# Activation transposes moved off the tensor engine to 32×32 vector-engine block transposes plus SBUF-to-SBUF DMAs, with timed rests in the cooperative task stream

A Trainium2 kernel in Tile, reviewed for correctness before it was run.

## The reference

~~~python
import jax
import jax.numpy as jnp
from jax import lax
import numpy as np
D_MODEL = 2048
BATCH = 1
SEQ = 256
DEPTH = 2
CHUNK = 64
N_MEM = 256
N_BRANCH = 4
BRANCH_WIDTH = D_MODEL // 4
HEAD_DIM = 128
N_HEADS = BRANCH_WIDTH // HEAD_DIM
IDX_HEADS = 8
IDX_DIM = 64
TOPK_MAX = 256
Q_BLOCK = 128
ROPE_BASE = 10000.0
EPS = 1e-6
W = BRANCH_WIDTH
SPLIT_SIZES = (W, W, W, W, IDX_HEADS * IDX_DIM, IDX_DIM, IDX_HEADS,
               W, W, W, W,
               W, W, W, W,
               W, W,
               N_BRANCH * D_MODEL)
IN_WIDTH = sum(SPLIT_SIZES)
kernel_name = 'hybrid_dsa_retnet_hgrn2_gated_block'
def rms_norm(x, g):
    xf = x.astype(jnp.float32)
    y = xf * lax.rsqrt(jnp.mean(xf * xf, axis=-1, keepdims=True) + EPS)
    return (y * g.astype(jnp.float32)).astype(x.dtype)
def head_rms_norm(t, g):
    tf = t.astype(jnp.float32)
    y = tf * lax.rsqrt(jnp.mean(tf * tf, axis=-1, keepdims=True) + EPS)
    return (y * g.astype(jnp.float32)).astype(t.dtype)
def split_cols(u):
    parts = []
    off = 0
    for n in SPLIT_SIZES:
        parts.append(u[..., off:off + n])
        off += n
    return parts
def rope_tables(seq):
    inv = ROPE_BASE ** (-jnp.arange(0, HEAD_DIM, 2, dtype=jnp.float32) / HEAD_DIM)
    ang = jnp.arange(seq, dtype=jnp.float32)[:, None] * inv[None, :]
    return jnp.cos(ang), jnp.sin(ang)
def rope(t, cos, sin):
    half = HEAD_DIM // 2
    t1 = t[..., :half].astype(jnp.float32)
    t2 = t[..., half:].astype(jnp.float32)
    c, s = cos[:, None, :], sin[:, None, :]
    return jnp.concatenate([t1 * c - t2 * s, t1 * s + t2 * c], axis=-1).astype(t.dtype)
def sparse_index_attention(q, k, v, qi, ki, wi):
    B, S, H, Dh = q.shape
    n_sel = min(TOPK_MAX, S // 4)
    nb = S // Q_BLOCK
    key_chunk = jnp.arange(S) // CHUNK
    def to_blocks(t):
        return jnp.moveaxis(t.reshape(B, nb, Q_BLOCK, *t.shape[2:]), 1, 0)
    def block(args):
        start, qb, qib, wib = args
        q_chunk = (start + jnp.arange(Q_BLOCK)) // CHUNK
        visible = key_chunk[None, :] <= q_chunk[:, None]
        rel = jax.nn.relu(jnp.einsum('bqhd,bsd->bqhs', qib, ki).astype(jnp.float32) * IDX_DIM ** -0.5)
        score = jnp.einsum('bqh,bqhs->bqs', wib.astype(jnp.float32) * IDX_HEADS ** -0.5, rel)
        score = jnp.where(visible[None], score, -jnp.inf)
        _, sel = lax.top_k(score, n_sel)
        sel_ok = key_chunk[sel] <= q_chunk[None, :, None]
        ks = jax.vmap(lambda kk, ii: kk[ii])(k, sel)
        vs = jax.vmap(lambda vv, ii: vv[ii])(v, sel)
        logits = jnp.einsum('bqhd,bqkhd->bhqk', qb, ks).astype(jnp.float32) * HEAD_DIM ** -0.5
        logits = jnp.where(sel_ok[:, None], logits, -jnp.inf)
        p = jax.nn.softmax(logits, axis=-1).astype(vs.dtype)
        return jnp.einsum('bhqk,bqkhd->bqhd', p, vs)
    starts = jnp.arange(nb) * Q_BLOCK
    out = lax.map(block, (starts, to_blocks(q), to_blocks(qi), to_blocks(wi)))
    return jnp.moveaxis(out, 0, 1).reshape(B, S, H, Dh)
def retention(q, k, v):
    B, S, H, d = q.shape
    nc = S // CHUNK
    q = q.astype(jnp.float32).reshape(B, nc, CHUNK, H, d)
    k = k.astype(jnp.float32).reshape(B, nc, CHUNK, H, d)
    v = v.astype(jnp.float32).reshape(B, nc, CHUNK, H, d)
    log_g = jnp.log1p(-jnp.exp2(-5.0 - jnp.arange(H, dtype=jnp.float32)))
    pos = jnp.arange(CHUNK, dtype=jnp.float32)
    intra = jnp.exp(log_g[:, None, None] * jnp.abs(pos[:, None] - pos[None, :]))
    s = jnp.einsum('bnchd,bnehd->bnhce', q, k) * intra
    o_intra = jnp.einsum('bnhce,bnehd->bnchd', s, v)
    k_dec = k * jnp.exp(log_g[None, :] * (CHUNK - 1 - pos)[:, None])[:, :, None]
    kv = jnp.einsum('bnehd,bnehv->nbhdv', k_dec, v)
    chunk_decay = jnp.exp(log_g * CHUNK)[None, :, None, None]
    def step(state, kv_n):
        return chunk_decay * state + kv_n, state
    _, s_prev = lax.scan(step, jnp.zeros_like(kv[0]), kv)
    q_dec = q * jnp.exp(log_g[None, :] * (pos + 1.0)[:, None])[:, :, None]
    o_inter = jnp.einsum('bnchd,nbhdv->bnchv', q_dec, s_prev)
    return (o_intra + o_inter).reshape(B, S, H, d)
def hgrn2(f, i, q):
    B, S, H, d = q.shape
    nc = S // CHUNK
    f = f.astype(jnp.float32).reshape(B, nc, CHUNK, H, d)
    i = i.astype(jnp.float32).reshape(B, nc, CHUNK, H, d)
    q = q.astype(jnp.float32).reshape(B, nc, CHUNK, H, d)
    kin = 1.0 - f
    def tmaj(t):
        return jnp.moveaxis(t, 2, 0)
    def step(state, inp):
        f_t, k_t, i_t, q_t = inp
        state = f_t[..., None] * state + k_t[..., None] * i_t[..., None, :]
        return state, jnp.einsum('bnhd,bnhdv->bnhv', q_t, state)
    s0 = jnp.zeros((B, nc, H, d, d), jnp.float32)
    s_local, o_intra = lax.scan(step, s0, (tmaj(f), tmaj(kin), tmaj(i), tmaj(q)))
    o_intra = jnp.moveaxis(o_intra, 0, 2)
    cum = jnp.cumsum(jnp.log(f), axis=2)
    chunk_decay = jnp.exp(cum[:, :, -1])
    def cstep(state, inp):
        dec, sl = inp
        return dec[..., None] * state + sl, state
    _, s_prev = lax.scan(cstep, jnp.zeros((B, H, d, d), jnp.float32),
                         (jnp.moveaxis(chunk_decay, 1, 0), jnp.moveaxis(s_local, 1, 0)))
    o_inter = jnp.einsum('bnchd,nbhdv->bnchv', q * jnp.exp(cum), s_prev)
    return (o_intra + o_inter).reshape(B, S, H, d)
def memory_attention(q, mk, mv):
    logits = jnp.einsum('bshd,bmhd->bhsm', q, mk).astype(jnp.float32) * HEAD_DIM ** -0.5
    p = jax.nn.softmax(logits, axis=-1).astype(mv.dtype)
    return jnp.einsum('bhsm,bmhd->bshd', p, mv)
def hybrid_layer(x, mem, norm_g, w_in, qk_g, ret_g, hgrn_g, lb, w_mem_kv, w_branch, w_out, cos, sin):
    B, S, _ = x.shape
    dt = x.dtype
    h = rms_norm(x, norm_g)
    u = h @ w_in
    (a_q, a_k, a_v, a_z, a_qi, a_ki, a_wi,
     b_q, b_k, b_v, b_z,
     c_f, c_i, c_q, c_z,
     m_q, m_z, gates) = split_cols(u)
    def heads(t):
        return t.reshape(t.shape[0], t.shape[1], N_HEADS, HEAD_DIM)
    y_a = sparse_index_attention(head_rms_norm(heads(a_q), qk_g[0]), head_rms_norm(heads(a_k), qk_g[1]),
                                 heads(a_v), a_qi.reshape(B, S, IDX_HEADS, IDX_DIM), a_ki, a_wi)
    y_b = retention(rope(heads(b_q), cos, sin), rope(heads(b_k), cos, sin) * HEAD_DIM ** -0.5, heads(b_v))
    y_b = head_rms_norm(y_b, ret_g)
    f = lb + (1.0 - lb) * jax.nn.sigmoid(heads(c_f).astype(jnp.float32))
    y_c = head_rms_norm(hgrn2(f, heads(c_i), heads(c_q)), hgrn_g)
    mkv = mem @ w_mem_kv
    m_k, m_v = mkv[..., :W], mkv[..., W:]
    y_m = memory_attention(head_rms_norm(heads(m_q), qk_g[2]), head_rms_norm(heads(m_k), qk_g[3]), heads(m_v))
    gate_all = gates.reshape(B, S, N_BRANCH, D_MODEL)
    merged = jnp.zeros_like(x)
    for n, (y, z) in enumerate(((y_a, a_z), (y_b, b_z), (y_c, c_z), (y_m, m_z))):
        branch = y.reshape(B, S, W).astype(dt) * jax.nn.silu(z)
        merged = merged + jax.nn.sigmoid(gate_all[:, :, n]) * (branch @ w_branch[n])
    return x + merged @ w_out
def setup_inputs(seed: int = 0) -> dict:
    key = jax.random.key(seed)
    ks = jax.random.split(key, 12)
    x = jax.random.normal(ks[0], (BATCH, SEQ, D_MODEL), jnp.float32)
    mem = jax.random.normal(ks[1], (BATCH, N_MEM, D_MODEL), jnp.float32)
    norm_g = 1.0 + 0.02 * jax.random.normal(ks[2], (DEPTH, D_MODEL), jnp.float32)
    w_in = jax.random.normal(ks[3], (DEPTH, D_MODEL, IN_WIDTH), jnp.float32) * D_MODEL ** -0.5
    qk_norm_g = 1.0 + 0.02 * jax.random.normal(ks[4], (DEPTH, 4, HEAD_DIM), jnp.float32)
    ret_norm_g = 1.0 + 0.02 * jax.random.normal(ks[5], (DEPTH, N_HEADS, HEAD_DIM), jnp.float32)
    hgrn_norm_g = 1.0 + 0.02 * jax.random.normal(ks[6], (DEPTH, N_HEADS, HEAD_DIM), jnp.float32)
    lb_logits = 0.5 * jax.random.normal(ks[7], (DEPTH, N_HEADS, HEAD_DIM), jnp.float32)
    w_mem_kv = jax.random.normal(ks[8], (DEPTH, D_MODEL, 2 * W), jnp.float32) * D_MODEL ** -0.5
    w_branch = jax.random.normal(ks[9], (DEPTH, N_BRANCH, W, D_MODEL), jnp.float32) * W ** -0.5
    w_out = jax.random.normal(ks[10], (DEPTH, D_MODEL, D_MODEL), jnp.float32) * D_MODEL ** -0.5
    return {'x': x, 'mem': mem, 'norm_g': norm_g, 'w_in': w_in, 'qk_norm_g': qk_norm_g,
            'ret_norm_g': ret_norm_g, 'hgrn_norm_g': hgrn_norm_g, 'lb_logits': lb_logits,
            'w_mem_kv': w_mem_kv, 'w_branch': w_branch, 'w_out': w_out}
def reference(x, mem, norm_g, w_in, qk_norm_g, ret_norm_g, hgrn_norm_g, lb_logits, w_mem_kv, w_branch, w_out):
    seq = x.shape[1]
    p = jax.nn.softmax(lb_logits.astype(jnp.float32), axis=0)
    lower_bounds = jnp.cumsum(p, axis=0) - p[0:1]
    cos, sin = rope_tables(seq)
    for l in range(DEPTH):
        x = hybrid_layer(x, mem, norm_g[l], w_in[l], qk_norm_g[l], ret_norm_g[l], hgrn_norm_g[l],
                         lower_bounds[l], w_mem_kv[l], w_branch[l], w_out[l], cos, sin)
    return x
_drawn_inputs = setup_inputs
def setup_inputs(seed=0):
    import zlib
    import numpy as np
    out = dict(_drawn_inputs(seed))
    spreads = {}
    factors = {'qk_norm_g': 8.0, 'ret_norm_g': 5.241, 'hgrn_norm_g': 5.611}
    for name, (base, spread) in spreads.items():
        noise = np.random.default_rng([zlib.crc32(name.encode()), seed]).standard_normal(out[name].shape)
        drawn = base * np.exp(spread * noise) if base else spread * noise
        out[name] = jnp.asarray(drawn.astype(out[name].dtype))
    for name, factor in factors.items():
        out[name] = (out[name] * factor).astype(out[name].dtype)
    return out
~~~

## The kernel before

This version passed the check below.

~~~python
from collections import deque
from contextlib import ExitStack
import numpy as np
import concourse.bass as bass
import concourse.tile as tile
from concourse import mybir
from concourse._compat import with_exitstack
F32 = mybir.dt.float32
F32R = mybir.dt.float32r
U8 = mybir.dt.uint8
AF = mybir.ActivationFunctionType
OP = mybir.AluOpType
AX = mybir.AxisListType
DM, S, L, W, NH, HD, CH = 2048, 256, 2, 512, 4, 128, 64
NIH, NID, TOPK = 8, 64, 64
EPS = 1e-6
ISQ = HD ** -0.5
NEG, TAKEN, BETWEEN = -3.0e38, -3.3e38, -3.1e38
O_AQ, O_AK, O_AV, O_AZ, O_QI, O_KI = 0, 512, 1024, 1536, 2048, 2560
O_BQ, O_BK, O_BV, O_BZ = 2632, 3144, 3656, 4168
O_CF, O_CI, O_CQ, O_CZ = 4680, 5192, 5704, 6216
O_MQ, O_MZ, O_G = 6728, 7240, 7752
INW = O_G + 4 * DM
BR_ORDER = (2, 0, 1, 3)
CHUNKS = (
    [(O_CF, 512), (O_CQ, 512), (O_CI, 512), (O_CZ, 512)]
    + [(O_QI, 256), (O_QI + 256, 328), (O_AQ, 512), (O_AK, 512), (O_AV, 512), (O_AZ, 512)]
    + [(O_BQ, 512), (O_BK, 512), (O_BV, 512), (O_BZ, 512), (O_MQ, 512), (O_MZ, 512)]
    + [(O_G + n * DM + d * 512, 512) for d in range(4) for n in BR_ORDER]
)
CHUNK_AT, _o = {}, 0
for _c, _n in CHUNKS:
    CHUNK_AT[_c] = _o
    _o += DM * _n
assert _o == DM * INW
C_ID, C_D, C_COS, C_SIN, C_LEV = 0, 128, 128 + 1536, 128 + 1536 + 256, 128 + 1536 + 512
LEVELS = [1, 2, 4, 8, 16, 32, 64]
C_END = C_LEV + 64 * len(LEVELS)
def shape_constants():
    c = np.zeros((128, C_END), np.float32)
    c[:, C_ID:C_ID + 128] = np.eye(128, dtype=np.float32)
    log_g = np.log1p(-np.exp2(-5.0 - np.arange(NH)))
    t = np.arange(S)
    dist = np.abs(t[None, :] - t[:, None])
    seen = (t[:, None] // CH) <= (t[None, :] // CH)
    dec = np.where(seen[:, None, :], np.exp(log_g[None, :, None] * dist[:, None, :]), 0.0) * ISQ
    c[:, C_D:C_D + 1024] = dec[:128].reshape(128, 1024)
    c[:, C_D + 1024:C_D + 1536] = dec[128:, :, 128:].reshape(128, 512)
    inv = np.float32(10000.0) ** (-np.arange(0, HD, 2, dtype=np.float32) / np.float32(HD))
    ang = t.astype(np.float32)[:, None] * inv[None, :]
    cos, sin = np.cos(ang), np.sin(ang)
    for i in range(2):
        r = slice(128 * i, 128 * i + 128)
        c[:, C_COS + 128 * i:C_COS + 128 * i + 128] = np.concatenate([cos[r], cos[r]], 1)
        c[:, C_SIN + 128 * i:C_SIN + 128 * i + 128] = np.concatenate([-sin[r], sin[r]], 1)
    s = np.arange(128)
    for i, h in enumerate(LEVELS):
        b = np.arange(64) // h
        c[:, C_LEV + 64 * i:C_LEV + 64 * i + 64] = (
            (s[:, None] // (2 * h) == b[None, :]) & ((s[:, None] // h) % 2 == 0))
    return c
class Task:
    def __init__(self, steps):
        self.steps, self.done, self.value = steps, False, None
    def step(self):
        try:
            return next(self.steps) is not BLOCKED
        except StopIteration as e:
            self.done, self.value = True, e.value
            return True
BLOCKED = object()
MEM_ORDER = (
    ((0, 0), (1, 0), (0, 1), (1, 1), (0, 2), (0, 3), (1, 2), (1, 3)),
    ((0, 0), (0, 1), (0, 2), (0, 3), (1, 0), (1, 1), (1, 2), (1, 3)),
)
GEN, HL, RAW = 18, 4, 4
class Stream:
    def __init__(self):
        self.loaded = self.cut = self.used = 0
        self.raw, self.parts, self.tasks = deque(), deque(), []
    def add(self, steps):
        t = Task(steps)
        self.tasks.append(t)
        return t
    def pump(self):
        for t in list(self.tasks):
            moved = t.step()
            if t.done:
                self.tasks.remove(t)
            if moved:
                return True
        return False
    def finish(self, t):
        while not t.done:
            moved = t.step()
            if t.done:
                self.tasks.remove(t)
            elif not moved:
                ahead = self.tasks[:self.tasks.index(t)]
                assert any(u.step() for u in ahead)
                self.tasks = [u for u in self.tasks if not u.done]
        return t.value
def gemm_plan(wmem, win, wbr, wout):
    p = []
    def add(src, off, n, nb=4):
        p.extend((src, off + b * 512 * n, n) for b in range(nb))
    for l in range(L):
        p.extend((wmem, (2 * l + i) * DM * 512 + b * 512 * 512, 512) for i, b in MEM_ORDER[l])
    for l in range(L):
        for c, n in CHUNKS[:16]:
            add(win, l * DM * INW + CHUNK_AT[c], n)
        for d in range(4):
            for n in BR_ORDER:
                add(win, l * DM * INW + CHUNK_AT[O_G + n * DM + d * 512], 512)
                add(wbr, ((l * 4 + n) * 4 + d) * W * 512, 512, 1)
        for c in range(4):
            add(wout, (l * 4 + c) * DM * 512, 512)
    return p
def wait_for(box, key):
    while key not in box:
        yield BLOCKED
    return box[key]
@with_exitstack
def trunk(ctx: ExitStack, tc: tile.TileContext, x, xt, memt, ng, qkg, hg, lbl, win, wmem, wbr, wout,
          cf, out):
    nc = tc.nc
    te, ve, ac, po, sy = nc.tensor, nc.vector, nc.scalar, nc.gpsimd, nc.sync
    cst = ctx.enter_context(tc.tile_pool(name="cst", bufs=1))
    wpool = ctx.enter_context(tc.tile_pool(name="wpool", bufs=HL))
    gen = ctx.enter_context(tc.tile_pool(name="gen", bufs=GEN))
    xtp = ctx.enter_context(tc.tile_pool(name="xtp", bufs=8))
    sml = ctx.enter_context(tc.tile_pool(name="sml", bufs=24))
    psg = ctx.enter_context(tc.tile_pool(name="psg", bufs=2, space=bass.MemoryType.PSUM))
    psb = ctx.enter_context(tc.tile_pool(name="psb", bufs=2, space=bass.MemoryType.PSUM))
    def G(shape, name, dt=F32):
        return gen.tile(shape, dt, tag="g", name=name)
    def SM(n, name):
        return sml.tile([128, n], F32, tag="s", name=name)
    def PB(name):
        return psb.tile([128, 1024], F32, tag="pb", name=name)
    def dram(t, off, pitch, n):
        return bass.AP(tensor=t.tensor, offset=t.offset + off, ap=[[pitch, 128], [1, n]])
    xs = cst.tile([128, 2, DM], F32, name="xs")
    csb = cst.tile([128, C_END], F32, name="csb")
    msb = cst.tile([128, len(LEVELS) * 512], U8, name="msb")
    ngs = cst.tile([128, L, 16], F32, name="ngs")
    qks = cst.tile([128, L, 4], F32, name="qks")
    hgs = cst.tile([128, 2, W], F32, name="hgs")
    lbs = cst.tile([128, L, NH], F32, name="lbs")
    nhalf = cst.tile([128, 1], F32, name="nhalf")
    ident = csb[:, C_ID:C_ID + 128]
    ve.memset(nhalf, -0.5)
    plan = gemm_plan(wmem, win, wbr, wout)
    stream = Stream()
    def load(fine=False):
        src, off, n = plan[stream.loaded]
        raw = wpool.tile([128, 4, n], F32, tag="raw", name="raw", bufs=RAW)
        stream.loaded += 1
        stream.raw.append((raw, n))
        def part(a, b):
            sy.dma_start(raw[:, a:b, :].rearrange("p k n -> p (k n)"), dram(src, off + a * n, 4 * n, (b - a) * n))
        if fine:
            return part
        part(0, 4)
    def split_weights(fine=False):
        raw, n = stream.raw[0]
        j = stream.cut % 2
        hi = wpool.tile([128, 2, n], F32R, tag="hi", name="whi")
        lo = wpool.tile([128, 2, n], F32R, tag="lo", name="wlo")
        for a, b in [(0, 1), (1, 2)] if fine else [(0, 2)]:
            r = raw[:, 2 * j + a:2 * j + b, :]
            ac.copy(hi[:, a:b, :], r)
            ve.tensor_sub(lo[:, a:b, :], r, hi[:, a:b, :].bitcast(F32))
        stream.parts.append((hi, lo))
        stream.cut += 1
        if j:
            stream.raw.popleft()
            if stream.loaded < len(plan):
                load()
    def gemms(lhs, outs, n, names, tail=False, order=None, then=None):
        tiles = [psg.tile([128, 2, 512], F32, tag="pg", name=name) for name in names]
        nb = len(lhs)
        for o, b in order or [(o, b) for o in range(len(outs)) for b in range(nb)]:
            if isinstance(lhs[b], Task):
                lhs[b] = stream.finish(lhs[b])
            ah, al = lhs[b]
            ps, (src, off) = tiles[o], outs[o]
            assert plan[stream.used // 2] == (src, off + b * 512 * n, n)
            for j in range(2):
                wh, wl = stream.parts.popleft()
                steps = [(k, t) for k in range(2) for t in range(2)]
                if tail and b == nb - 1 and j:
                    steps.sort(key=lambda kt: kt[1])
                for k, t in steps:
                    c = slice(t * 128, t * 128 + 128)
                    first, last = b == 0 and j == 0 and k == 0, b == nb - 1 and j == 1 and k == 1
                    te.matmul(ps[:, t, :n], ah[:, 2 * j + k, c], wh[:, k, :], start=first, stop=False)
                    te.matmul(ps[:, t, :n], ah[:, 2 * j + k, c], wl[:, k, :], start=False, stop=False)
                    te.matmul(ps[:, t, :n], al[:, 2 * j + k, c], wh[:, k, :], start=False, stop=last)
                stream.used += 1
                stream.pump()
                if stream.cut < 2 * len(plan):
                    split_weights()
            if then and b == nb - 1:
                then[o](ps)
        return tiles
    def gemm(lhs, src, off, n, name, tail=False):
        return gemms(lhs, [(src, off)], n, [name], tail)[0]
    def split(src, pool, tag, name):
        hi = pool.tile([128, 4, 256], F32R, tag=tag, name=name + "h")
        lo = pool.tile([128, 4, 256], F32R, tag=tag, name=name + "l")
        ac.copy(hi, src)
        ve.tensor_sub(lo, src, hi.bitcast(F32))
        return hi, lo
    def split_scaled(src, g, pool, tag, name):
        hi = pool.tile([128, 4, 256], F32R, tag=tag, name=name + "h")
        lo = pool.tile([128, 4, 256], F32R, tag=tag, name=name + "l")
        for k in range(4):
            ac.activation(hi[:, k, :], src[:, k, :], AF.Copy, scale=g[:, k:k + 1])
            ve.scalar_tensor_tensor(lo[:, k, :], src[:, k, :], g[:, k:k + 1], hi.bitcast(F32)[:, k, :],
                                    op0=OP.mult, op1=OP.subtract)
        return hi, lo
    def rsq(ss, n, scale, name):
        v = SM(n, name + "v")
        ve.tensor_scalar(v, ss, scale, EPS, op0=OP.mult, op1=OP.add)
        r = SM(n, name + "r")
        po.tensor_tensor(r, v, nhalf.to_broadcast([128, n]), op=OP.pow)
        return r
    def transposed(src, name):
        ps = PB(name).rearrange("p (h t) -> p h t", h=4)
        for h in range(4):
            for t in range(2):
                te.transpose(ps[:, h, t * 128:t * 128 + 128], src[:, t, h * 128:h * 128 + 128], ident)
        return ps
    def evac(ps, rs, name, n=512):
        u = G([128, 2, n], name)
        for t in range(2):
            if rs is None:
                ac.copy(u[:, t, :], ps[:, t, :n])
            else:
                ac.activation(u[:, t, :], ps[:, t, :n], AF.Copy, scale=rs[:, t:t + 1])
        return u
    def bc(a, n):
        return a[:, :, None].to_broadcast([128, a.shape[1], n])
    def normed_t(ps, rs, g, name):
        sq = G([128, 2, 512], name + "sq")
        for t in range(2):
            ac.activation(sq[:, t, :], ps[:, t, :], AF.Square, scale=1.0 if rs is None else rs[:, t:t + 1])
        ss = SM(8, name + "ss")
        ve.reduce_sum(ss, sq.rearrange("p t (h d) -> p (t h) d", h=4), axis=AX.X)
        r = rsq(ss, 8, 1.0 / HD, name)
        qn = G([128, 2, 512], name + "n")
        for t in range(2):
            o = qn[:, t, :].rearrange("p (h d) -> p h d", h=4)
            i = ps[:, t, :].rearrange("p (h d) -> p h d", h=4)
            rb = bc(r[:, 4 * t:4 * t + 4], HD)
            if rs is None:
                ve.tensor_mul(o, i, rb)
            else:
                ve.scalar_tensor_tensor(o, i, rs[:, t:t + 1], rb, op0=OP.mult, op1=OP.mult)
        def turn():
            yield
            pt = transposed(qn, name + "pt")
            qt = G([128, 4, 256], name + "t")
            ac.activation(qt, pt, AF.Copy, scale=g)
            return qt
        return turn()
    def gate_path(ps, rs, name):
        sg = G([128, 2, 512], name + "sg")
        zs = G([128, 2, 512], name + "zs")
        for t in range(2):
            ac.activation(sg[:, t, :], ps[:, t, :], AF.Sigmoid, scale=rs[:, t:t + 1])
            ve.scalar_tensor_tensor(zs[:, t, :], ps[:, t, :], rs[:, t:t + 1], sg[:, t, :],
                                    op0=OP.mult, op1=OP.mult)
        return zs
    def branch_t(y, name):
        return split(transposed(y, name + "pt"), gen, "g", name)
    def head_norm(ps, zs, g, name):
        v = ps.rearrange("p (a d) -> p a d", a=8)
        zg = G([128, 2, 512], name + "zg")
        po.tensor_tensor(zg, zs, g[:, None, :].to_broadcast([128, 2, W]), op=OP.mult)
        sq = G([128, 8, 128], name + "sq")
        ac.activation(sq, v, AF.Square)
        ss = SM(8, name + "ss")
        ve.reduce_sum(ss, sq, axis=AX.X)
        r = rsq(ss, 8, 1.0 / HD, name)
        y1 = G([128, 8, 128], name + "y1")
        ve.tensor_mul(y1, v, bc(r, HD))
        y = G([128, 2, 512], name + "y")
        po.tensor_tensor(y, y1.rearrange("p (t h) d -> p t (h d)", t=2), zg, op=OP.mult)
        yield
        yield
        return branch_t(y, name)
    def attend(box, names, keys, name):
        qt = yield from wait_for(box, names[0])
        kt = yield from wait_for(box, names[1])
        masks = None
        if names[4] is not None:
            masks = yield from wait_for(box, names[4])
        y = G([128, 2, 512], name + "y")
        for t in range(2):
            nk = keys[t]
            nb = nk // 128
            lg = PB(f"{name}lg{t}")[:, :4 * nk].rearrange("p (h s) -> p h s", h=4)
            for h in range(4):
                te.matmul(lg[:, h, :], qt[:, h, t * 128:t * 128 + 128], kt[:, h, :nk], start=True, stop=True)
            yield
            if masks is not None:
                lm = G([128, 4, nk], f"{name}lm{t}")
                ve.tensor_add(lm, lg, masks[t][:, None, :].to_broadcast([128, 4, nk]))
                lg = lm
            mx = SM(4, f"{name}mx{t}")
            ve.reduce_max(mx, lg, axis=AX.X)
            nm = SM(4, f"{name}nm{t}")
            ve.tensor_scalar(nm, mx, -ISQ, None, op0=OP.mult)
            p = G([128, 4, nk], f"{name}p{t}")
            sm = SM(4, f"{name}sm{t}")
            for h in range(4):
                ac.activation(p[:, h, :], lg[:, h, :], AF.Exp, bias=nm[:, h:h + 1], scale=ISQ,
                              accum_out=sm[:, h:h + 1])
            rc = SM(4, f"{name}rc{t}")
            ve.reciprocal(rc, sm)
            yield
            pp = PB(f"{name}pp{t}")[:, :4 * nk].rearrange("p (h s) -> p h s", h=4)
            for h in range(4):
                for b in range(nb):
                    te.transpose(pp[:, h, b * 128:b * 128 + 128], p[:, h, b * 128:b * 128 + 128], ident)
            pt = G([128, 4, nk], f"{name}pT{t}")
            ac.copy(pt, pp)
            v = yield from wait_for(box, names[2])
            yield
            ov = PB(f"{name}ov{t}")[:, :512].rearrange("p (h d) -> p h d", h=4)
            for h in range(4):
                for b in range(nb):
                    te.matmul(ov[:, h, :], pt[:, h, b * 128:b * 128 + 128], v[:, b, h * 128:h * 128 + 128],
                              start=b == 0, stop=b == nb - 1)
            on = G([128, 4, 128], f"{name}on{t}")
            ve.tensor_mul(on, ov, bc(rc, HD))
            zs = yield from wait_for(box, names[3])
            po.tensor_tensor(y[:, t, :], on.rearrange("p h d -> p (h d)"), zs[:, t, :], op=OP.mult)
            yield
        yield
        yield
        yield
        return branch_t(y, name)
    def selection(qi0, qi1, name):
        wv = SM(16, name + "w").rearrange("p (t h) -> p t h", t=2)
        ve.tensor_scalar(wv, qi1[:, :, 320:328], NIH ** -0.5, None, op0=OP.mult)
        kk = G([128, 2, 2, 64], name + "kk")
        po.tensor_copy(kk, qi1[:, :, None, 256:320].to_broadcast([128, 2, 2, 64]))
        ps = PB(name + "kp")
        for t in range(2):
            te.transpose(ps[:, t * 128:t * 128 + 128], kk[:, t].rearrange("p a d -> p (a d)"), ident)
        kit = G([128, 256], name + "kt")
        ac.copy(kit, ps[:, :256])
        yield
        ps = PB(name + "qp").rearrange("p (b t) -> p b t", b=4)
        for b in range(4):
            src = (qi0, qi1)[b // 2]
            for t in range(2):
                te.transpose(ps[:, b, t * 128:t * 128 + 128], src[:, t, (b % 2) * 128:(b % 2) * 128 + 128], ident)
        qit = G([128, 4, 256], name + "qt")
        ac.copy(qit, ps)
        masks = []
        for t in range(2):
            nk = 128 * (t + 1)
            per = 1024 // nk
            sc = G([128, nk], f"{name}sc{t}")
            for g in range(8 // per):
                yield
                ps = PB(f"{name}rp{t}{g}").rearrange("p (h s) -> p h s", h=per)
                for h in range(g * per, g * per + per):
                    j = (h % 2) * (per // 2) + (h % per) // 2
                    q = slice((h % 2) * 64, (h % 2) * 64 + 64)
                    te.matmul(ps[:, j, :], qit[q, h // 2, t * 128:t * 128 + 128], kit[q, :nk],
                              start=True, stop=True)
                rl = G([128, per, nk], f"{name}rl{t}{g}")
                ac.activation(rl, ps, AF.Relu, scale=NID ** -0.5)
                for h in range(g * per, g * per + per):
                    j = (h % 2) * (per // 2) + (h % per) // 2
                    if h == 0:
                        ve.tensor_scalar(sc, rl[:, j, :], wv[:, t, h:h + 1], None, op0=OP.mult)
                    else:
                        ve.scalar_tensor_tensor(sc, rl[:, j, :], wv[:, t, h:h + 1], sc, op0=OP.mult, op1=OP.add)
            ve.memset(sc[0:64, nk - 64:nk], NEG)
            m8 = [SM(8, f"{name}m8{t}{i}") for i in range(2)]
            for i in range(TOPK // 8):
                if i % 2 == 0:
                    yield
                ve.max(m8[i % 2], sc)
                ve.match_replace(sc, m8[i % 2], sc, TAKEN)
            mk = G([128, nk], f"{name}mk{t}")
            ve.tensor_scalar(mk, sc, BETWEEN, -1.0e30, op0=OP.is_gt, op1=OP.mult)
            masks.append(mk)
        return masks
    def rope_t(ps, rs, name):
        a = G([128, 2, 512], name + "a")
        b = G([128, 2, 512], name + "b")
        for t in range(2):
            pv = ps[:, t, :].rearrange("p (h d) -> p h d", h=4)
            av = a[:, t, :].rearrange("p (h d) -> p h d", h=4)
            bv = b[:, t, :].rearrange("p (h d) -> p h d", h=4)
            ct = csb[:, C_COS + 128 * t:C_COS + 128 * t + 128][:, None, :].to_broadcast([128, 4, 128])
            st = csb[:, C_SIN + 128 * t:C_SIN + 128 * t + 128][:, None, :].to_broadcast([128, 4, 128])
            ve.scalar_tensor_tensor(av, pv, rs[:, t:t + 1], ct, op0=OP.mult, op1=OP.mult)
            for lo, hi in ((0, 64), (64, 0)):
                ve.scalar_tensor_tensor(bv[:, :, lo:lo + 64], pv[:, :, hi:hi + 64], rs[:, t:t + 1],
                                        st[:, :, lo:lo + 64], op0=OP.mult, op1=OP.mult)
        po.tensor_tensor(a, a, b, op=OP.add)
        def turn():
            yield
            pt = transposed(a, name + "pt")
            o = G([128, 4, 256], name + "t")
            ac.copy(o, pt)
            return o
        return turn()
    def mix_values(blocks, v, name):
        ps = PB(name + "o").rearrange("p (t h d) -> p t h d", t=2, h=4)
        a00, a01, a11 = blocks
        for h in range(4):
            d = slice(h * 128, h * 128 + 128)
            te.matmul(ps[:, 0, h, :], a00(h), v[:, 0, d], start=True, stop=True)
        for h in range(4):
            d = slice(h * 128, h * 128 + 128)
            te.matmul(ps[:, 1, h, :], a01(h), v[:, 0, d], start=True, stop=False)
            te.matmul(ps[:, 1, h, :], a11(h), v[:, 1, d], start=False, stop=True)
        return ps.rearrange("p t h d -> p (t h d)")
    def retention_scores(qt, kt, name):
        p0 = PB(name + "s0").rearrange("p (h t) -> p h t", h=4)
        for h in range(4):
            te.matmul(p0[:, h, :], kt[:, h, 0:128], qt[:, h, :], start=True, stop=True)
        s0 = G([128, 4, 256], name + "s0s")
        ve.tensor_mul(s0, p0, csb[:, C_D:C_D + 1024].rearrange("p (h t) -> p h t", h=4))
        yield
        p1 = PB(name + "s1")[:, :512].rearrange("p (h t) -> p h t", h=4)
        for h in range(4):
            te.matmul(p1[:, h, :], kt[:, h, 128:256], qt[:, h, 128:256], start=True, stop=True)
        s1 = G([128, 4, 128], name + "s1s")
        ve.tensor_mul(s1, p1, csb[:, C_D + 1024:C_D + 1536].rearrange("p (h t) -> p h t", h=4))
        return (lambda h: s0[:, h, 0:128]), (lambda h: s0[:, h, 128:256]), (lambda h: s1[:, h, :])
    def hgrn_scores(uf, uq, lb, olb, name):
        pf = transposed(uf, name + "fp")
        f = G([128, 4, 256], name + "f")
        ac.activation(f, pf, AF.Sigmoid)
        for h in range(4):
            ve.tensor_scalar(f[:, h, :], f[:, h, :], olb[:, h:h + 1], lb[:, h:h + 1], op0=OP.mult, op1=OP.add)
        yield
        kd = G([128, 4, 256], name + "k")
        ve.tensor_scalar(kd, f, -1.0, 1.0, op0=OP.mult, op1=OP.add)
        pq = transposed(uq, name + "qp")
        q0 = G([128, 4, 256], name + "q0")
        ac.copy(q0, pq)
        qd = G([128, 4, 256], name + "q")
        ve.tensor_mul(qd, q0, f)
        yield
        ps = PB(name + "dg").rearrange("p (g t) -> p g t", g=8)
        for g in range(8):
            c = slice((g % 2) * 128, (g % 2) * 128 + 128)
            te.matmul(ps[:, g, :], kd[:, g // 2, c], q0[:, g // 2, c], start=True, stop=True)
        a = G([128, 8, 128], name + "A")
        ve.tensor_mul(a, ps, ident[:, None, :].to_broadcast([128, 8, 128]))
        tot = f.rearrange("p h t -> p (h t)")
        for i, m in enumerate(LEVELS):
            nb = 64 // m
            yield
            ps = PB(f"{name}l{i}")[:, :512]
            for g in range(8):
                c = slice((g % 2) * 128, (g % 2) * 128 + 128)
                te.matmul(ps[:, g * 64:g * 64 + 64].rearrange("p (b j) -> p b j", j=m), kd[:, g // 2, c],
                          qd[:, g // 2, c].rearrange("p (b two j) -> p b two j", two=2, j=m)[:, :, 1, :],
                          start=True, stop=True)
            ve.copy_predicated(
                a.rearrange("p g (b two j) -> p (g b) two j", two=2, j=m)[:, :, 1, :],
                msb[:, i * 512:i * 512 + 512].rearrange("p (b j) -> p b j", j=m),
                ps.rearrange("p (b j) -> p b j", j=m))
            tv = tot.rearrange("p (b two) -> p b two", two=2)
            qv = qd.rearrange("p h (b two j) -> p (h b) two j", two=2, j=m)
            kv = kd.rearrange("p h (b two j) -> p (h b) two j", two=2, j=m)
            ve.tensor_mul(qv[:, :, 1, :], qv[:, :, 1, :], tv[:, :, 0:1].to_broadcast([128, 8 * nb, m]))
            ve.tensor_mul(kv[:, :, 0, :], kv[:, :, 0, :], tv[:, :, 1:2].to_broadcast([128, 8 * nb, m]))
            if m < 64:
                nt = G([128, 8 * nb], f"{name}T{i}")
                ve.tensor_mul(nt, tv[:, :, 0], tv[:, :, 1])
                tot = nt
        yield
        ps = PB(name + "x")[:, :512].rearrange("p (h t) -> p h t", h=4)
        for h in range(4):
            te.matmul(ps[:, h, :], kd[:, h, 0:128], qd[:, h, 128:256], start=True, stop=True)
        ax = G([128, 4, 128], name + "AX")
        ac.copy(ax, ps)
        return (lambda h: a[:, 2 * h, :]), (lambda h: ax[:, h, :]), (lambda h: a[:, 2 * h + 1, :])
    memx = []
    for b in range(4):
        raw = G([128, 4, 256], "memr")
        hi = G([128, 4, 256], "memh", F32R)
        lo = G([128, 4, 256], "meml", F32R)
        for k0, k1 in [(0, 1), (1, 2), (2, 4)] if b == 0 else [(0, 4)]:
            if b == 0 and k0 == 0:
                part = load(True)
                part(0, 1)
            sy.dma_start(raw[:, k0:k1, :], memt[:, 4 * b + k0:4 * b + k1, :])
            if b == 0:
                for k in range(max(k0, 1), k1):
                    part(k, k + 1)
            ac.copy(hi[:, k0:k1, :], raw[:, k0:k1, :])
            ve.tensor_sub(lo[:, k0:k1, :], raw[:, k0:k1, :], hi[:, k0:k1, :].bitcast(F32))
            if b == 0 and k0 > 0:
                split_weights(True)
        memx.append((hi, lo))
        if stream.loaded < RAW:
            load()
        if b >= 2 and len(stream.parts) < HL:
            split_weights()
    box = {}
    def keep(key, steps):
        box[key] = yield from steps
    def constants():
        sy.dma_start(csb[:, :C_D], cf[:, :C_D])
        sy.dma_start(qks, qkg)
        yield
        sy.dma_start(ngs, ng)
        sy.dma_start(lbs, lbl)
        yield
        xh = []
        for b in range(4):
            raw = G([128, 4, 256], "xr")
            sy.dma_start(raw, xt[:, 4 * b:4 * b + 4, :])
            yield
            yield
            xh.append(split_scaled(raw, ngs[:, 0, 4 * b:4 * b + 4], xtp, "xt", f"x0{b}"))
        ssq = SM(8, "ssq0")
        for c in range(4):
            sy.dma_start(xs[:, :, c * 512:c * 512 + 512], x[:, :, c * 512:c * 512 + 512])
            yield
            yield
            for t in range(2):
                sq = G([128, 512], "xsq")
                ac.activation(sq, xs[:, t, c * 512:c * 512 + 512], AF.Square,
                              accum_out=ssq[:, t * 4 + c:t * 4 + c + 1])
        rs = rms(ssq, 0)
        sy.dma_start(csb[:, C_D:], cf[:, C_D:])
        for i in range(len(LEVELS)):
            po.tensor_copy(msb[:, 512 * i:512 * i + 512].rearrange("p (g t) -> p g t", g=8),
                           csb[:, C_LEV + 64 * i:C_LEV + 64 * i + 64][:, None, :].to_broadcast([128, 8, 64]))
        lower_bounds()
        return xh, rs
    lbv = cst.tile([128, L, NH], F32, name="lbv")
    olb = cst.tile([128, L, NH], F32, name="olb")
    def lower_bounds():
        mx, e, sm = SM(4, "lbm"), SM(8, "lbe").rearrange("p (l h) -> p l h", l=2), SM(4, "lbsum")
        ve.tensor_max(mx, lbs[:, 0, :], lbs[:, 1, :])
        for l in range(L):
            ve.tensor_sub(e[:, l, :], lbs[:, l, :], mx)
        ac.activation(e, e, AF.Exp)
        ve.tensor_add(sm, e[:, 0, :], e[:, 1, :])
        ve.reciprocal(sm, sm)
        for l in range(L):
            ve.tensor_mul(e[:, l, :], e[:, l, :], sm)
        ve.tensor_sub(lbv[:, 0, :], e[:, 0, :], e[:, 0, :])
        ve.tensor_add(sm, e[:, 0, :], e[:, 1, :])
        ve.tensor_sub(lbv[:, 1, :], sm, e[:, 0, :])
        ve.tensor_scalar(olb, lbv, -1.0, 1.0, op0=OP.mult, op1=OP.add)
    def rms(ssq, l):
        s2 = SM(2, f"ss{l}")
        ve.reduce_sum(s2, ssq.rearrange("p (t c) -> p t c", t=2), axis=AX.X)
        return rsq(s2, 2, 1.0 / DM, f"rs{l}")
    start = stream.add(constants())
    for l in range(L):
        def keys_of(ps, l=l):
            stream.add(keep(f"mk{l}", normed_t(ps, None, qks[:, l, 3:4], f"mk{l}")))
        def values_of(ps, l=l):
            box[f"mv{l}"] = evac(ps, None, f"mv{l}")
        gemms(memx, [(wmem, (2 * l + i) * DM * 512) for i in range(2)], 512, ["mk", "mv"], order=MEM_ORDER[l],
              then=[keys_of, values_of])
    xh, rs = stream.finish(start)
    for l in range(L):
        sy.dma_start(hgs.rearrange("p a b -> p (a b)"), hg[l].partition_broadcast(128))
        def proj(c0, n=512, name="u"):
            return gemm(xh, win, l * DM * INW + CHUNK_AT[c0], n, name)
        def key(n, l=l):
            return f"{n}{l}"
        def mixed(scores, v, z, g, name):
            sc = yield from wait_for(box, key(scores))
            vt = yield from wait_for(box, key(v))
            zs = yield from wait_for(box, key(z))
            yield
            return (yield from head_norm(mix_values(sc, vt, name), zs, g, name + "n"))
        def retain():
            q = yield from wait_for(box, key("bq"))
            k = yield from wait_for(box, key("bk"))
            return (yield from retention_scores(q, k, "b"))
        br = {}
        ps = proj(O_CF)
        if isinstance(rs, Task):
            rs = stream.finish(rs)
        uf = evac(ps, rs, "uf")
        uq = evac(proj(O_CQ), rs, "uq")
        stream.add(keep(key("cs"), hgrn_scores(uf, uq, lbv[:, l, :], olb[:, l, :], "c")))
        br[2] = stream.add(mixed("cs", "ci", "cz", hgs[:, 1, :], "c"))
        box[key("ci")] = evac(proj(O_CI), rs, "ci")
        box[key("cz")] = gate_path(proj(O_CZ), rs, "cz")
        qi0 = evac(proj(O_QI, 256), rs, "qi0", 256)
        qi1 = evac(proj(O_QI + 256, 328), rs, "qi1", 328)
        stream.add(keep(key("ix"), selection(qi0, qi1, "ix")))
        stream.add(keep(key("aq"), normed_t(proj(O_AQ), rs, qks[:, l, 0:1], "aq")))
        stream.add(keep(key("ak"), normed_t(proj(O_AK), rs, qks[:, l, 1:2], "ak")))
        br[0] = stream.add(attend(box, [key(n) for n in ("aq", "ak", "av", "az", "ix")], (128, 256), "a"))
        box[key("av")] = evac(proj(O_AV), rs, "av")
        box[key("az")] = gate_path(proj(O_AZ), rs, "az")
        stream.add(keep(key("bq"), rope_t(proj(O_BQ), rs, "bq")))
        stream.add(keep(key("bk"), rope_t(proj(O_BK), rs, "bk")))
        stream.add(keep(key("bs"), retain()))
        br[1] = stream.add(mixed("bs", "bv", "bz", hgs[:, 0, :], "b"))
        box[key("bv")] = evac(proj(O_BV), rs, "bv")
        box[key("bz")] = gate_path(proj(O_BZ), rs, "bz")
        stream.add(keep(key("mq"), normed_t(proj(O_MQ), rs, qks[:, l, 2:3], "mq")))
        br[3] = stream.add(attend(box, [key("mq"), f"mk{l}", f"mv{l}", key("mz"), None], (256, 256), "m"))
        box[key("mz")] = gate_path(proj(O_MZ), rs, "mz")
        def merged(acc, d):
            yield
            return split(transposed(acc, "mgp"), gen, "g", f"mg{d}")
        mg = []
        for d in range(4):
            acc = G([128, 2, 512], f"acc{d}")
            for i, n in enumerate(BR_ORDER):
                pg = proj(O_G + n * DM + d * 512)
                gt = G([128, 2, 512], "gate")
                for t in range(2):
                    ac.activation(gt[:, t, :], pg[:, t, :], AF.Sigmoid, scale=rs[:, t:t + 1])
                if isinstance(br[n], Task):
                    br[n] = stream.finish(br[n])
                pb = gemm([br[n]], wbr, ((l * 4 + n) * 4 + d) * W * 512, 512, "bw")
                if i == 0:
                    ve.tensor_mul(acc, pb, gt)
                else:
                    ve.tensor_mul(gt, pb, gt)
                    (ve if i == 3 else po).tensor_tensor(acc, acc, gt, op=OP.add)
            mg.append(stream.add(merged(acc, d)))
        def turned(c, xc, nssq, l=l):
            yield
            r = split_scaled(transposed(xc, "xp"), ngs[:, l + 1, 4 * c:4 * c + 4], xtp, "xt", f"x1{c}")
            for t in range(2):
                sq = G([128, 512], "xsq")
                ac.activation(sq, xc[:, t, :], AF.Square, accum_out=nssq[:, t * 4 + c:t * 4 + c + 1])
            return r
        def scale_of(nssq):
            yield
            return rms(nssq, 1)
        if l + 1 < L:
            nssq = SM(8, "ssq1")
        nx = []
        for c in range(4):
            ps = gemm(mg, wout, (l * 4 + c) * DM * 512, 512, "wo", tail=l == L - 1 and c == 3)
            for t in range(2):
                xc = xs[:, t, c * 512:c * 512 + 512]
                ve.tensor_add(xc, ps[:, t, :], xc)
                if l == L - 1:
                    sy.dma_start(out[:, t, c * 512:c * 512 + 512], xc)
            if l + 1 < L:
                nx.append(stream.add(turned(c, xs[:, :, c * 512:c * 512 + 512], nssq)))
        if l + 1 < L:
            xh, rs = nx, stream.add(scale_of(nssq))
def _cols(w, chunks):
    parts = [w[:, c:c + n].reshape(-1, 4, 128, n).transpose(0, 2, 1, 3).reshape(-1) for c, n in chunks]
    return np.concatenate(parts)
def _layout(inputs):
    a = {k: np.asarray(v) for k, v in inputs.items()}
    flat = [(c, 512) for c in range(0, DM, 512)]
    x = a["x"][0]
    r = {
        "x": x.reshape(2, 128, DM).transpose(1, 0, 2),
        "xt": x.T.reshape(16, 128, S).transpose(1, 0, 2),
        "memt": a["mem"][0].T.reshape(16, 128, S).transpose(1, 0, 2),
        "ng": a["norm_g"].reshape(L, 16, 128).transpose(2, 0, 1),
        "qkg": a["qk_norm_g"].transpose(2, 0, 1),
        "hg": np.stack([a["ret_norm_g"].reshape(L, W), a["hgrn_norm_g"].reshape(L, W)], 1).reshape(L, 2 * W),
        "lbl": a["lb_logits"].transpose(2, 0, 1),
        "win": np.concatenate([_cols(a["w_in"][l], CHUNKS) for l in range(L)]),
        "wmem": np.concatenate([_cols(a["w_mem_kv"][l], flat[:2]) for l in range(L)]),
        "wbr": np.concatenate([_cols(a["w_branch"][l, n], flat) for l in range(L) for n in range(4)]),
        "wout": np.concatenate([_cols(a["w_out"][l], flat) for l in range(L)]),
    }
    r["cf"] = shape_constants()
    return {k: np.ascontiguousarray(v) for k, v in r.items()}
def kernel(**inputs):
    import concourse.bacc as bacc
    from concourse.bass_utils import run_bass_kernel_spmd
    nc = bacc.Bacc("TRN2", target_bir_lowering=False, num_devices=1)
    arrays, args = {}, []
    for name, v in _layout(inputs).items():
        arrays[f"in_{name}"] = v
        args.append(nc.dram_tensor(f"in_{name}", v.shape, mybir.dt.from_np(v.dtype), kind="ExternalInput").ap())
    args.append(nc.dram_tensor("out_0", (128, 2, DM), F32, kind="ExternalOutput").ap())
    with tile.TileContext(nc, schedule_with_timeline_sim=True) as tc:
        with tc.manual_schedule(engines={mybir.EngineType.SP}):
            trunk(tc, *args)
    r = run_bass_kernel_spmd(nc, [arrays], core_ids=[0])
    got = r.results[0]["out_0"]
    return np.ascontiguousarray(got.transpose(1, 0, 2)).reshape(1, S, DM)
~~~

## The change

The change frees the tensor engine and PSUM from transposes. `fold` transposes 32×32 blocks on the vector engine, then sixteen sync-queue DMAs move each block to its mirrored place, giving a full 128×128 transpose per block in SBUF. Because the DMAs take time, `Stream` gains a tick counter and a `rest` generator, so a task steps aside for a few half-blocks of matmul work while other tasks run. Every user of `transposed` becomes a generator that delegates to it, and several PSUM evacuation copies disappear.

~~~diff
--- before.py
+++ after.py
@@ -75,15 +75,20 @@
 )
 GEN, HL, RAW = 18, 4, 4
 class Stream:
     def __init__(self):
-        self.loaded = self.cut = self.used = 0
+        self.loaded = self.cut = self.used = self.ticks = self.idle = 0
         self.raw, self.parts, self.tasks = deque(), deque(), []
     def add(self, steps):
         t = Task(steps)
         self.tasks.append(t)
         return t
+    def rest(self, n):
+        until = self.ticks + n
+        while self.ticks < until:
+            yield BLOCKED
     def pump(self):
+        self.ticks += 1
         for t in list(self.tasks):
             moved = t.step()
             if t.done:
                 self.tasks.remove(t)
@@ -96,9 +101,12 @@
             if t.done:
                 self.tasks.remove(t)
             elif not moved:
                 ahead = self.tasks[:self.tasks.index(t)]
-                assert any(u.step() for u in ahead)
+                if not any(u.step() for u in ahead):
+                    self.ticks += 1
+                    self.idle += 1
+                    assert self.idle < 1000
                 self.tasks = [u for u in self.tasks if not u.done]
         return t.value
 def gemm_plan(wmem, win, wbr, wout):
     p = []
@@ -225,14 +233,29 @@
         ve.tensor_scalar(v, ss, scale, EPS, op0=OP.mult, op1=OP.add)
         r = SM(n, name + "r")
         po.tensor_tensor(r, v, nhalf.to_broadcast([128, n]), op=OP.pow)
         return r
+    def fold(cuts, nb, name):
+        inner = G([128, nb, 128], name + "i")
+        at = 0
+        for shape, src in cuts:
+            n = int(np.prod(shape))
+            part = inner[:, at:at + n, :]
+            if len(shape) == 2:
+                part = part.rearrange("p (a b) c -> p a b c", a=shape[0])
+            ve.transpose(part, src)
+            at += n
+        yield from stream.rest(1)
+        whole = G([128, nb, 128], name)
+        for i in range(4):
+            for j in range(4):
+                a, b = slice(32 * i, 32 * i + 32), slice(32 * j, 32 * j + 32)
+                sy.dma_start(whole[b, :, a], inner[a, :, b])
+        yield from stream.rest(4)
+        return whole
     def transposed(src, name):
-        ps = PB(name).rearrange("p (h t) -> p h t", h=4)
-        for h in range(4):
-            for t in range(2):
-                te.transpose(ps[:, h, t * 128:t * 128 + 128], src[:, t, h * 128:h * 128 + 128], ident)
-        return ps
+        u = yield from fold([((4, 2), src.rearrange("p t (h c) -> p h t c", h=4))], 8, name)
+        return u.rearrange("p (h t) c -> p h (t c)", h=4)
     def evac(ps, rs, name, n=512):
         u = G([128, 2, n], name)
         for t in range(2):
             if rs is None:
@@ -259,12 +282,11 @@
             else:
                 ve.scalar_tensor_tensor(o, i, rs[:, t:t + 1], rb, op0=OP.mult, op1=OP.mult)
         def turn():
             yield
-            pt = transposed(qn, name + "pt")
-            qt = G([128, 4, 256], name + "t")
-            ac.activation(qt, pt, AF.Copy, scale=g)
-            return qt
+            pt = yield from transposed(qn, name + "pt")
+            ac.activation(pt, pt, AF.Copy, scale=g)
+            return pt
         return turn()
     def gate_path(ps, rs, name):
         sg = G([128, 2, 512], name + "sg")
         zs = G([128, 2, 512], name + "zs")
@@ -273,9 +295,10 @@
             ve.scalar_tensor_tensor(zs[:, t, :], ps[:, t, :], rs[:, t:t + 1], sg[:, t, :],
                                     op0=OP.mult, op1=OP.mult)
         return zs
     def branch_t(y, name):
-        return split(transposed(y, name + "pt"), gen, "g", name)
+        u = yield from transposed(y, name + "pt")
+        return split(u, gen, "g", name)
     def head_norm(ps, zs, g, name):
         v = ps.rearrange("p (a d) -> p a d", a=8)
         zg = G([128, 2, 512], name + "zg")
         po.tensor_tensor(zg, zs, g[:, None, :].to_broadcast([128, 2, W]), op=OP.mult)
@@ -288,10 +311,9 @@
         ve.tensor_mul(y1, v, bc(r, HD))
         y = G([128, 2, 512], name + "y")
         po.tensor_tensor(y, y1.rearrange("p (t h) d -> p t (h d)", t=2), zg, op=OP.mult)
         yield
-        yield
-        return branch_t(y, name)
+        return (yield from branch_t(y, name))
     def attend(box, names, keys, name):
         qt = yield from wait_for(box, names[0])
         kt = yield from wait_for(box, names[1])
         masks = None
@@ -320,14 +342,10 @@
                               accum_out=sm[:, h:h + 1])
             rc = SM(4, f"{name}rc{t}")
             ve.reciprocal(rc, sm)
             yield
-            pp = PB(f"{name}pp{t}")[:, :4 * nk].rearrange("p (h s) -> p h s", h=4)
-            for h in range(4):
-                for b in range(nb):
-                    te.transpose(pp[:, h, b * 128:b * 128 + 128], p[:, h, b * 128:b * 128 + 128], ident)
-            pt = G([128, 4, nk], f"{name}pT{t}")
-            ac.copy(pt, pp)
+            pt = yield from fold([((4 * nb,), p.rearrange("p h (b s) -> p (h b) s", b=nb))], 4 * nb, f"{name}pT{t}")
+            pt = pt.rearrange("p (h b) s -> p h (b s)", h=4)
             v = yield from wait_for(box, names[2])
             yield
             ov = PB(f"{name}ov{t}")[:, :512].rearrange("p (h d) -> p h d", h=4)
             for h in range(4):
@@ -339,29 +357,20 @@
             zs = yield from wait_for(box, names[3])
             po.tensor_tensor(y[:, t, :], on.rearrange("p h d -> p (h d)"), zs[:, t, :], op=OP.mult)
             yield
         yield
-        yield
-        yield
-        return branch_t(y, name)
+        return (yield from branch_t(y, name))
     def selection(qi0, qi1, name):
         wv = SM(16, name + "w").rearrange("p (t h) -> p t h", t=2)
         ve.tensor_scalar(wv, qi1[:, :, 320:328], NIH ** -0.5, None, op0=OP.mult)
         kk = G([128, 2, 2, 64], name + "kk")
         po.tensor_copy(kk, qi1[:, :, None, 256:320].to_broadcast([128, 2, 2, 64]))
-        ps = PB(name + "kp")
-        for t in range(2):
-            te.transpose(ps[:, t * 128:t * 128 + 128], kk[:, t].rearrange("p a d -> p (a d)"), ident)
-        kit = G([128, 256], name + "kt")
-        ac.copy(kit, ps[:, :256])
-        yield
-        ps = PB(name + "qp").rearrange("p (b t) -> p b t", b=4)
-        for b in range(4):
-            src = (qi0, qi1)[b // 2]
-            for t in range(2):
-                te.transpose(ps[:, b, t * 128:t * 128 + 128], src[:, t, (b % 2) * 128:(b % 2) * 128 + 128], ident)
-        qit = G([128, 4, 256], name + "qt")
-        ac.copy(qit, ps)
+        yield
+        kit = yield from fold([((2,), kk.rearrange("p t a d -> p t (a d)"))], 2, name + "kt")
+        kit = kit.rearrange("p t s -> p (t s)")
+        qit = yield from fold([((2, 2), u[:, :, :256].rearrange("p t (b c) -> p b t c", b=2)) for u in (qi0, qi1)],
+                              8, name + "qt")
+        qit = qit.rearrange("p (b t) s -> p b (t s)", b=4)
         masks = []
         for t in range(2):
             nk = 128 * (t + 1)
             per = 1024 // nk
@@ -408,12 +417,9 @@
                                         st[:, :, lo:lo + 64], op0=OP.mult, op1=OP.mult)
         po.tensor_tensor(a, a, b, op=OP.add)
         def turn():
             yield
-            pt = transposed(a, name + "pt")
-            o = G([128, 4, 256], name + "t")
-            ac.copy(o, pt)
-            return o
+            return (yield from transposed(a, name + "pt"))
         return turn()
     def mix_values(blocks, v, name):
         ps = PB(name + "o").rearrange("p (t h d) -> p t h d", t=2, h=4)
         a00, a01, a11 = blocks
@@ -438,19 +444,16 @@
         s1 = G([128, 4, 128], name + "s1s")
         ve.tensor_mul(s1, p1, csb[:, C_D + 1024:C_D + 1536].rearrange("p (h t) -> p h t", h=4))
         return (lambda h: s0[:, h, 0:128]), (lambda h: s0[:, h, 128:256]), (lambda h: s1[:, h, :])
     def hgrn_scores(uf, uq, lb, olb, name):
-        pf = transposed(uf, name + "fp")
-        f = G([128, 4, 256], name + "f")
-        ac.activation(f, pf, AF.Sigmoid)
+        f = yield from transposed(uf, name + "f")
+        ac.activation(f, f, AF.Sigmoid)
         for h in range(4):
             ve.tensor_scalar(f[:, h, :], f[:, h, :], olb[:, h:h + 1], lb[:, h:h + 1], op0=OP.mult, op1=OP.add)
         yield
         kd = G([128, 4, 256], name + "k")
         ve.tensor_scalar(kd, f, -1.0, 1.0, op0=OP.mult, op1=OP.add)
-        pq = transposed(uq, name + "qp")
-        q0 = G([128, 4, 256], name + "q0")
-        ac.copy(q0, pq)
+        q0 = yield from transposed(uq, name + "q0")
         qd = G([128, 4, 256], name + "q")
         ve.tensor_mul(qd, q0, f)
         yield
         ps = PB(name + "dg").rearrange("p (g t) -> p g t", g=8)
@@ -616,10 +619,10 @@
         stream.add(keep(key("mq"), normed_t(proj(O_MQ), rs, qks[:, l, 2:3], "mq")))
         br[3] = stream.add(attend(box, [key("mq"), f"mk{l}", f"mv{l}", key("mz"), None], (256, 256), "m"))
         box[key("mz")] = gate_path(proj(O_MZ), rs, "mz")
         def merged(acc, d):
-            yield
-            return split(transposed(acc, "mgp"), gen, "g", f"mg{d}")
+            u = yield from transposed(acc, "mgp")
+            return split(u, gen, "g", f"mg{d}")
         mg = []
         for d in range(4):
             acc = G([128, 2, 512], f"acc{d}")
             for i, n in enumerate(BR_ORDER):
@@ -636,10 +639,10 @@
                     ve.tensor_mul(gt, pb, gt)
                     (ve if i == 3 else po).tensor_tensor(acc, acc, gt, op=OP.add)
             mg.append(stream.add(merged(acc, d)))
         def turned(c, xc, nssq, l=l):
-            yield
-            r = split_scaled(transposed(xc, "xp"), ngs[:, l + 1, 4 * c:4 * c + 4], xtp, "xt", f"x1{c}")
+            u = yield from transposed(xc, "xp")
+            r = split_scaled(u, ngs[:, l + 1, 4 * c:4 * c + 4], xtp, "xt", f"x1{c}")
             for t in range(2):
                 sq = G([128, 512], "xsq")
                 ac.activation(sq, xc[:, t, :], AF.Square, accum_out=nssq[:, t * 4 + c:t * 4 + c + 1])
             return r
~~~

## The check

The check is the build for the chip, then a run in the instruction-level simulator with its race detector on. The run must end, and the outputs must be finite and agree with the reference within bounds. The ways it can end:

A. it passes
B. a data race: two accesses to the same memory (SBUF, PSUM or DRAM) that nothing orders, a PSUM bank conflict among them
C. a semaphore race: a wait that different increments can meet, or an increment or clear that is not ordered with a wait and can change what the wait sees
D. deadlock or hang: instructions wait on each other for ever, whether the build finds the cycle, the simulator stops, or the run times out
E. NaN or inf turns up in an output or on the way
F. wrong values: finite, but they differ from the reference by more than the check allows
G. a read of memory that was never written or still holds another tile's data, or an access out of bounds
H. the build refuses the kernel: no space, an operand or instruction that the hardware rules do not allow, or a check of the builder such as low-precision accumulation
I. the chip stops the program with an error

## The review, before the run

**Index algebra of `fold`.** The Trainium skill's VectorE page says the vector transpose covers independent 32×32 blocks only. So `inner[32i+r, n, 32j+c] = src[32i+c, n, 32j+r]`. The DMA `whole[b, :, a] <- inner[a, :, b]` then gives `whole[y, n, x] = src[x, n, y]`, which is right. All sixteen blocks are written before any read.

**Layouts.** These match the old transposes:
- `(h t)` for `transposed`
- `(b t)` for `qit`, with `qi0` before `qi1`
- `t` for `kit`
- `(h b)` for the probabilities

The in-place `ac.activation(pt, pt, ...)` and `ac.activation(f, f, ...)` use identical patterns and are safe. Source patterns have at most three free dims. Whether the builder accepts fp32 and these ranks for `ve.transpose` is a small open risk.

**Generators.** All seven calls of `transposed` use `yield from`, and both calls of `branch_t` do too. `idle` is never reset, but about 24 folds per layer at five ticks each stay far below 1000.

**Slots of tag `g` (18).** Layer 0 at `d=3` is tight:
- `mk1` and `mv1`, eight branch tiles and four `mg` tiles make 14.
- `acc2` plus `inner` gives 16, and `inner` plus `whole` gives 16.
- `whole`, `hi` and `lo` give 17, then `gt` gives 17.

The attention phase peaks near 14, and `head_norm` stays within 16. SP runs in program order and each DMA's slot frees from earlier work, so no cycle appears. PSUM use only shrinks.

**Task ordering.** This deserves the least trust. A resting task yields `BLOCKED`, so `pump` goes on to the next task even though the first one just emitted work. Any task that relied on list order instead of `wait_for` can now overtake. Most consumers wait on `box` keys or go through `finish`. One does not:

`def scale_of(nssq): yield; return rms(nssq, 1)`

It relies on `turned(3)`, which sits ahead of it, having already written its columns of `nssq`. Before the change, `turned` opened with a plain `yield` and completed on the next step, so both pumps stopped at it and `scale_of` ran later.

Tracing the end of layer 0: `turned(0)` to `turned(2)` finish during the following `wout` gemms, since each needs six of eight pumps. Entering layer 1's `proj(O_CF)`, the tasks are `[turned(3), scale_of]`.
- Pump 1: `turned(3)` emits vector transposes, `rest(1)` returns `BLOCKED`, and `scale_of` takes its one `yield`.
- Pump 2: `turned(3)` emits its DMAs and enters `rest(4)`. `scale_of` resumes and emits `ve.reduce_sum(s2, nssq...)`.
- Pump 6: `turned(3)` finally emits `ac.activation(sq, ..., accum_out=nssq[:, t * 4 + c:t * 4 + c + 1])` for `c=3`.

The reduction over eight columns is therefore traced four pumps before columns 3 and 7 of `ssq1` are written. Tile takes its dependencies from trace order. It sees a read followed by a write, so it holds the late write behind the read and cannot repair the order. The `finish(nx[3])` call at `b == 3` comes after all six pumps, too late to help.

`ssq1` lives in `sml`, whose 24 slots have been recycled many times by then. Columns 3 and 7 hold bytes of an earlier small tile, or were never written. The simulator should stop at that read. If it did not, `rs` for layer 1 would be garbage or NaN.

**Numerics.** The moves are exact copies, so nothing else drifts.

**Other ordering.** Layer 0's `rs` is computed inside `constants` after all its `accum_out` writes, so it is sound.

Chances: A 6%, B 1%, C 1%, D 4%, E 4%, F 3%, G 72%, H 8%, I 1%.

Forecast: G

## The result

The version read memory that it had not written, or went out of bounds.

~~~text
RuntimeError: Attempt to read data for sbuf tensor ssq1_6806 (id: 1059) accessed memory that's potentially conflicting with
  - ixm811_2400 (line 146, id: 388)
~~~

## The repair

A later version passed the same check. Against the failing version:

~~~diff
--- before.py
+++ after.py
@@ -646,8 +646,9 @@
                 sq = G([128, 512], "xsq")
                 ac.activation(sq, xc[:, t, :], AF.Square, accum_out=nssq[:, t * 4 + c:t * 4 + c + 1])
             return r
-        def scale_of(nssq):
-            yield
+        def scale_of(nssq, ready):
+            while not all(t.done for t in ready):
+                yield BLOCKED
             return rms(nssq, 1)
         if l + 1 < L:
             nssq = SM(8, "ssq1")
@@ -662,7 +663,7 @@
             if l + 1 < L:
                 nx.append(stream.add(turned(c, xs[:, :, c * 512:c * 512 + 512], nssq)))
         if l + 1 < L:
-            xh, rs = nx, stream.add(scale_of(nssq))
+            xh, rs = nx, stream.add(scale_of(nssq, list(nx)))
 def _cols(w, chunks):
     parts = [w[:, c:c + n].reshape(-1, 4, 128, n).transpose(0, 2, 1, 3).reshape(-1) for c, n in chunks]
     return np.concatenate(parts)
~~~

## Why

**The fault.** `scale_of` had no link to the data it reads. Its body was one bare `yield` followed by `return rms(nssq, 1)`. It was correct only while `turned(3)`, ahead of it in the task list, always finished first.

`pump` stops at the first task whose step counts as moved; a step that yields `BLOCKED` does not count. Before the change, `turned` gave a plain `yield` and then ran to its end. Both steps counted as moved, so `scale_of` could not run until `turned(3)` was done.

The change put `yield from transposed(xc, "xp")` in its place, which reaches `stream.rest(1)` and `stream.rest(4)`. Now `turned(3)` emits work and yields `BLOCKED`, and `pump` passes on to the next task.

**Order of events.** `turned(3)` and then `scale_of` are added after the last `wout` gemm of layer 0. The pumps of layer 1's `proj(O_CF)` drive them:

- Pump 1: `turned(3)` emits the vector transposes and blocks in `rest(1)`. `scale_of` spends its only `yield`.
- Pump 2: `turned(3)` emits the sixteen DMAs and blocks in `rest(4)`. `scale_of` runs `rms`, which traces `ve.reduce_sum(s2, ssq.rearrange(...))` over all eight columns.
- Pumps 3 to 5: `turned(3)` stays blocked.
- Pump 6: `turned(3)` traces its two `accum_out=nssq[:, t * 4 + c:t * 4 + c + 1]` writes. With `c` = 3 they fill columns 3 and 7.

The reduction was therefore traced while columns 3 and 7 were unwritten. Tile derives dependencies from the traced order, so it saw a read and then a write and could not reverse them. The other six columns had been written by `turned(0)` to `turned(2)`, and the first of those writes gave `ssq1` its slot.

**The message.** `ssq1` and `ixm811` are both `SM(8, ...)` tiles in the 24-slot pool `sml`. The name `ixm811` is the second top-8 buffer of `selection` for `t` = 1. `ssq1` took over bytes that tile had held, and bytes that `ssq1` had not written still belonged to it. The simulator refused the read. The message gives neither the columns nor the reading instruction; those come from the code.

**The repair.** The loop `while not all(t.done for t in ready): yield BLOCKED` replaces the bare `yield`. `scale_of` now cannot reach `rms` until every `turned` task has ended. By the same count, `turned(3)` ends at pump 6 and `scale_of` runs at pump 7 at the earliest. The writes are traced before the read, and Tile then orders them. This is a cure: the reduction reads eight real sums.

The copy in `scale_of(nssq, list(nx))` is needed as well. `gemms` executes `lhs[b] = stream.finish(lhs[b])` on `xh`, which is the list `nx` itself, so finished tasks there become tuples with no `.done`.

No line of the repair is unrelated. `fold`, its DMAs, the rest counts and the `g` slots are untouched, and the repaired version passed the same check.

**Not settled.** What values the stale columns held, and how far the output would have drifted, was not run.

## On a chip

Yes, by the code: the reduction would sum stale bytes in columns 3 and 7 in place of the last quarter of the squares, giving a wrong layer 1 `rs`, and nothing in the kernel would report it. Synchronisation cannot help, because the traced order itself puts the read before the write. No chip run is shown.

## The review in hindsight

The review forecast G and named the cause. The deciding step was asking which tasks rely on list order instead of `wait_for`, now that "a resting task yields `BLOCKED`, so `pump` goes on to the next task". That singled out `scale_of`. The pump count then placed the reduction at pump 2 and the missing writes at pump 6, and identified columns 3 and 7.

It left open whether those columns held "bytes of an earlier small tile, or were never written". The message settles this for the earlier tile, `ixm811`. The repaired version's pass agrees with its finding that the index algebra, generator calls and slot counts were sound. One phrase is too strong: 49 tiles were taken from the 24 slots of `sml` before `ssq1`, which is about two rounds and not "many times". The forecast does not rest on it, and no real flaw shows in the step that mattered.

## What to carry to other kernels

When a change adds waiting points to tasks in a cooperative scheduler, list every later task that reads what they write, and check that each one waits on a completion flag and not on a fixed number of yields or on list position. Tile orders accesses as they are traced, so a consumer traced before its producer becomes a read of old bytes that no semaphore will correct. Where several tasks each fill some columns of one small tile, count the steps at which the last column is written and the first full read is traced.
